# A change to a kernel

A Trainium2 kernel in raw Bass. Each change is traced through the code before it is run; then its result is given, and at the end why.

## The inputs

From the reference program:

~~~python
D_MODEL = 1024
BATCH = 1
SEQ = 512
DEPTH = 2
CHUNK = 64
HEAD_DIM = 64
ATT_HEADS = 6
ATT_WIDTH = ATT_HEADS * HEAD_DIM
ATT_LEFT_CHUNKS = 8
ATT_BAND = (ATT_LEFT_CHUNKS + 1) * CHUNK
REL_CLIP = 128
CONV_WIDTH = D_MODEL // 4
CONV_KERNEL = 31
RET_HEADS = 6
RET_WIDTH = RET_HEADS * HEAD_DIM
D_MIX = ATT_WIDTH + CONV_WIDTH + RET_WIDTH
D_IN = 3 * ATT_WIDTH + 2 * CONV_WIDTH + 4 * RET_WIDTH
SPLITS = (ATT_WIDTH, 2 * ATT_WIDTH, 3 * ATT_WIDTH,
          3 * ATT_WIDTH + 2 * CONV_WIDTH,
          3 * ATT_WIDTH + 2 * CONV_WIDTH + RET_WIDTH,
          3 * ATT_WIDTH + 2 * CONV_WIDTH + 2 * RET_WIDTH,
          3 * ATT_WIDTH + 2 * CONV_WIDTH + 3 * RET_WIDTH)
D_FF = 4 * D_MODEL
ROPE_BASE = 10000.0
EPS = 1e-6
NEG_INF = -1e30
DEPTH_2 = 1
N_HEADS = 8
V_DIM = 2 * HEAD_DIM
ROPE_THETA = 10000.0
Q_BLOCK = 128
SSM_GROUP = 16
SSM_GROUPS = 32
SSM_WIDTH = SSM_GROUP * SSM_GROUPS
SSM_STATE = 64
DT_MIN = 0.001
DT_MAX = 0.1
D_FF_2 = 2816
CONV_WIDTH_2 = 3
def setup_inputs(seed=0):
    out = dict(first_inputs(seed))
    for name, value in second_inputs(seed + 1).items():
        if name != "x":
            out[name + "_2"] = value
    return out
def setup_inputs(seed=0):
    import zlib
    import numpy as np
    out = dict(_drawn_inputs(seed))
    spreads = {}
    factors = {'norm_mlp_pre': 2.988,
     'norm_mlp_post': 3.139,
     'conv_ln_g': 3.327,
     'conv_ln_b': 3.584,
     'norm1_gain_2': 8.0,
     'q_norm_gain_2': 8.0,
     'k_norm_gain_2': 8.0,
     'lambda_q1_2': 8.0,
     'lambda_k1_2': 8.0,
     'lambda_q2_2': 64.0,
     'lambda_k2_2': 64.0,
     'subln_gain_2': 28.855,
     'ssm_a_re_2': 64.0,
     'ssm_a_im_2': 64.0,
     'ssm_log_dt_2': 64.0,
     'ssm_b_re_2': 64.0,
     'ssm_b_im_2': 64.0,
     'ssm_c_re_2': 64.0,
     'ssm_c_im_2': 64.0,
     'b_glu_2': 36.384,
     'norm2_gain_2': 7.668,
     'conv_b_2': 7.76}
    for name, (base, spread) in spreads.items():
        noise = np.random.default_rng([zlib.crc32(name.encode()), seed]).standard_normal(out[name].shape)
        drawn = base * np.exp(spread * noise) if base else spread * noise
        out[name] = __import__('jax').numpy.asarray(drawn.astype(out[name].dtype))
    for name, factor in factors.items():
        out[name] = (out[name] * factor).astype(out[name].dtype)
    return out
~~~

## The kernel

This version passes the check below. Parts that the changes do not touch are left out, as marked.

~~~python
import itertools
from contextlib import ExitStack
import numpy as np
import concourse.bass as bass
from concourse import mybir
ALU = mybir.AluOpType
ACT = mybir.ActivationFunctionType
AX_X = mybir.AxisListType.X
F32 = mybir.dt.float32
F32R = mybir.dt.float32r
P = 128
T = 512
# ... lines 13 to 611 left out
def products(pe, m, s):
# ... lines 613 to 983 left out
    def hook(p):
# ... lines 985 to 991 left out
        for n in jobs_at(p, ROWS_AT):
            q_rows(n)
        for n in jobs_at(p, COLUMNS_AT):
            q_columns(n)
        for j in jobs_at(p, K_AT):
# ... lines 997 to 1057 left out
    between.append(lambda: o_mean(N_HEADS - 1))
    feature_major(4, ah=m.a_hi, al=m.a_lo, ready=parts_ready)
    feature_major(4, ah=m.a_hi, al=m.a_lo)
    feature_major(4, first=(m.s_hi, m.s_lo), ready=parts_ready)
    feature_major(4, first=(m.s_hi, m.s_lo), first_bank=4)
    def up(g, i):
        if isinstance(g, int) and g == 0:
            first_group(turned=False, mean_at=KD - 2)
        else:
            feature_major(4)
    def down(g, i):
        pe.wait_ge(s["h_lo"], c.up("h_lo", 2))
        feature_major(4, 1, first_bank=4, ah=m.h_hi[i], al=m.h_lo[i], ku=2, parts=2)
    mlp_order(pe, c, up, down, N_UP2, PER_PASS_2)
MEAN_PRE, ROOT_PRE = 6, 6
NEW, NEW_POST = (5, 6, 7), (4, 5, 6, 7)
FACTORS = [((4, 5), 0), ((6, 7), 1), ((4, 5), 2), ((6, 7), 3), ((4, 5), 0), ((6, 7), 1), ((4, 5), 2)]
SUM_OF = (0, 0, 4, 6, 6, 4, 2)
BUSY = (1, 4, 22, 4)
BANKS = dict(cu=(0, 1, 2, 3), aq=(4, 5, 0), ak=(1, 2, 3), av=(0, 1, 2, 3), rq=(0, 1, 2), rk=(0, 1, 2), rv=(0, 1, 2, 3), rg=(0, 1, 2))
TURN_BANKS, O_MEAN = (6, 3), (2,) * (N_HEADS - 1) + (5,)
ATT_STEPS = N_HEADS * NT + 9
GATE_STEPS = [*range(28), 29, 31, 33, 34]
def gate_part(n):
    unit, part = divmod(n, 4)
    within, half = divmod(part, 2) if n < 28 else (part % 2, part // 2)
    return 2 * unit + within, half
def gates_done(i):
    return [gate_part(n)[0] for n, step in enumerate(GATE_STEPS) if step + 1 == i and gate_part(n)[1]]
def head_at(i, lag):
    return (i - lag) // NT if i >= lag and (i - lag) % NT == NT - 1 and (i - lag) // NT < N_HEADS else None
def meant(i):
    return head_at(i, 6)
def normed(i):
    return head_at(i, 7)
def halved(i):
    return head_at(i, 8)
def attention_slots():
    slots, p = [], 0
    for g, (_, _, _, nb) in list(enumerate(IN_GROUPS))[4:]:
        for n in range(2 * (nb or NT)):
            turn = {7: 0, 8: 1, 11: 2, 13: 3, 15: 4, 17: 5}.get(p)
            slots.append((g, n % (nb or NT), n >= (nb or NT), [p], turn))
            p += 1
    g, b, done, steps, turn = slots[-1]
    slots[-1] = (g, b, done, list(range(p - 1, ATTENTION_STEPS + 1)), turn)
    return slots
def swaps(g, b):
    return {(4, 5): [0], (5, 0): [1], (5, 3): [2], (5, 5): [3], (6, 1): [4], (6, 3): [5]}.get((g, b), [])
PAIR_STEPS = B3 * NT
TURN_LAG, VALUE_LAG = 3, 5
ATTENTION_STEPS = 2 * PAIR_STEPS + VALUE_LAG
def scored(i):
    return i // 2 if i % 2 == 0 and i < 2 * PAIR_STEPS else None
def scaled(i):
    return i // 2 if i % 2 == 1 and i < 2 * PAIR_STEPS else None
def turned(i):
    return divmod(i - TURN_LAG, 2) if TURN_LAG <= i < 2 * PAIR_STEPS + TURN_LAG else None
def valued(i):
    return (i - VALUE_LAG) // 2 if i % 2 == 1 and VALUE_LAG <= i < 2 * PAIR_STEPS + VALUE_LAG else None
def attended(i):
    step = valued(i - 1)
    return step // NT if step is not None and step % NT == NT - 1 else None
MEAN, CENTER, VARIANCE, ROOT, SCALE, HIGH, LOW = range(7)
LAG, SCORES = 2, ((4, 5), (0, 1))
NORM_STEPS = {7: [(VARIANCE, 1)], 8: [(ROOT, 1)], 11: [(VARIANCE, 2)], 12: [(ROOT, 2), (SCALE, 1)], 13: [(HIGH, 1)],
              14: [(VARIANCE, 3), (ROOT, 3), (LOW, 1), (SCALE, 2)], 15: [(HIGH, 2)], 16: [(SCALE, 3), (HIGH, 3)],
              17: [(LOW, 2), (LOW, 3)]}
NORM_BANKS = {1: 3, 2: 3, 3: 5}
CONV_NORM = {2: (MEAN, CENTER), 4: (VARIANCE, ROOT), 6: (SCALE,)}
CONV_BANK = 3
Q_SPLIT, CONV_SPLIT = (1, 2, 3), (4, 5)
RETENTION_STEPS = max(NORM_STEPS) + 1
OUT_STEPS = (13, 15, 16, 17)
def pair_done(i):
    return (i - LAG) // NT if LAG <= i < PAIR_STEPS + LAG and (i - LAG) % NT == NT - 1 else None
def norm_steps(i):
    return NORM_STEPS.get(i, [])
def norm_tiles(m, item):
    x = m.qT if item == 2 else m.kT
# ... lines 1138 to 1154 stand in the diff
def in_order(x):
    return x.rearrange("p (n j) -> p j n", j=SUB)
def in_chunks(x):
    return x.rearrange("p (n j) -> p n j", j=SUB)
def state_step(p):
    return [(block, steps.index(p)) for block, steps in enumerate(STATES_AT) if p in steps]
def functions(act, a, m, s):
    c = Counts()
    def x_block(k):
        act.dma_start(m.x[:, k, :], a["x"][k * P:(k + 1) * P, :]).then_inc(s[f"x_loaded{k}"], 16)
    x_block(0)
    x_block(1)
    act.preload_act_table_set(LN_EXP)
    act.dma_start(m.tmul[:], a["tmul"]).then_inc(s["tmul_loaded"], 16)
    bank = m.bank
    unit = [0]
    for i in range(8):
        c.up(f"free{i}")
    def use(*banks):
        for b in banks:
            c.up(f"full{b}")
            c.up(f"free{b}")
    def full(b):
        use(b)
        act.wait_ge(s[f"full{b}"], c.at(f"full{b}"))
    def freed(b):
        act.wait_ge(s[f"free{b}"], c.at(f"free{b}"))
    def link(ins, name="act_step"):
        ins.then_inc(s[name], 1)
        act.wait_ge(s[name], c.up(name))
    def hi(done=None, n=UNIT, dmas=1):
        slot = unit[0] % 2
        unit[0] += 1
        act.wait_ge(s[f"w_loaded{slot}"], c.up(f"w_loaded{slot}", 16 * dmas))
        if done == "half":
            act.wait_ge(s["half_done"], c.up("half_done"))
        elif done is not None:
            act.wait_ge(s[f"full{done}"], c.at(f"full{done}"))
        act.activation(m.w_hi[slot][:, 0:n], m.raw[slot][:, 0:n], ACT.Copy).then_inc(s["w_hi"], 1)
    def evac(b, to, func=ACT.Copy, n=T, **kw):
        full(b)
        act.activation(to, bank[b][:, 0:n], func, **kw).then_inc(s[f"free{b}"], 1)
    def inverse_root(b, y, yy, eps=m.eps):
        full(b)
        link(act.activation(y, bank[b][:], ACT.Ln, bias=eps))
        link(act.activation(y, y, ACT.Exp, scale=-0.5))
        act.activation(yy, y, ACT.Square).then_inc(s["rough_root"], 1)
    def square(n, x):
        if n >= 4:
            act.wait_ge(s["squares_added"], c.at("squares_added") + max(1, n - 4))
        act.activation(m.squares[n % 4][:], x, ACT.Square).then_inc(s["squares_made"], 1)
        if n == KD - 1:
            c.up("squares_added", KD - 2)
    def root(b):
        full(b)
        act.activation(m.std, bank[b][:, 0:NT], ACT.Sqrt, bias=m.eps).then_inc(s[f"free{b}"], 1)
    def half_hi(slot, n):
        cols = slice(n * UNIT // 2, (n + 1) * UNIT // 2)
        act.activation(m.w_hi[slot][:, cols], m.raw[slot][:, cols], ACT.Copy).then_inc(s["w_hi"], 1)
    def post_square(k, x, column=None):
        at = k if column is None else column
        if k:
            act.wait_ge(s["post_squared"], c.at("post_squared"))
        c.up("post_squared")
        act.activation(m.unused[:], x, ACT.Square, accum_out=m.half_sums[:, at:at + 1]).then_inc(s["post_squared"], 1)
    def post_root(lo, hi):
        act.wait_ge(s["post_summed"], c.up("post_summed"))
        act.activation(m.post_std[:, lo:hi], m.post_sum[:, lo:hi], ACT.Sqrt, scale=1.0 / D, bias=m.eps).then_inc(s["post_rooted"], 1)
    def rates():
        par = m.par
        act.activation(par[:, DT, :], m.scol[:, SC["log_dt"]:SC["log_dt"] + NS], ACT.Exp).then_inc(s["param_act"], 1)
        act.wait_ge(s["param_dve"], N_PARAM_MAG)
        act.activation(par[:, MAG, :], par[:, RATE, :], ACT.Exp).then_inc(s["param_act"], 1)
    def directions():
        par = m.par
        act.wait_ge(s["param_dve"], N_PARAM_ARG)
        act.activation(par[:, SIN, :], par[:, SIN_ARG, :], ACT.Sin, scale=-TWO_PI).then_inc(s["param_act"], 1)
        act.activation(par[:, COS, :], par[:, COS_ARG, :], ACT.Sin, scale=-TWO_PI, bias=m.half_pi).then_inc(s["param_act"], 1)
    def turn_tables():
        act.wait_ge(s["param_dve"], N_PARAM_TABLE)
# ... lines 1235 to 1557 left out
    def jobs(p):
        for n in jobs_at(p, ROWS_AT):
            evac(7, m.q_rows[:])
        for j in jobs_at(p, K_AT):
# ... lines 1562 to 1566 left out
        for j in jobs_at(p, PARTNER_AT):
            fetch_partner(j)
        for n in jobs_at(p, COLUMNS_AT):
            use(7)
        if p == COLUMN_ROOT_AT:
# ... lines 1572 to 1738 left out
def arithmetic(dve, m, s):
# ... lines 1740 to 1755 left out
    def wait(name, k=1):
# ... lines 1757 to 2136 left out
        step(dve.tensor_tensor(flat(k + 1, 0), flat(k + 1, 0), part, ALU.subtract))
        step(dve.tensor_tensor(flat(k + 1, 1), flat(k, 0), bank[5][:], ALU.mult))
        step(dve.tensor_tensor(part, flat(k, 1), bank[4][:], ALU.mult))
        step(dve.tensor_tensor(flat(k + 1, 1), flat(k + 1, 1), part, ALU.add))
    at(N_PARAM_B)
    dve.sem_inc(s["free4"], 1)
    dve.sem_inc(s["free5"], 1)
    dve.wait_ge(s["x_parked"], 16)
    for x in m.state:
        ins = dve.memset(x[:, :, 0:1], 0.0)
    link(ins)
    def states(blk, stage):
        w0, w1, w2, w3 = (x[:] for x in m.w)
        sin, cos = m.sin_n[blk][:], m.cos_n[blk][:]
        if stage == 0:
            dve.wait_ge(s["turned"], blk + 1)
            for b in QUAD:
                full(b)
            re, im = (m.quad[:, :, part * P:(part + 1) * P] for part in range(2))
            by_strip = lambda x: x.rearrange("p (q n) -> p q n", q=4)
            dve.tensor_tensor(by_strip(w0), re, by_strip(cos), ALU.mult).then_inc(s["dve_step"], 1)
            c.up("dve_step")
            dve.tensor_tensor(by_strip(w2), re, by_strip(sin), ALU.mult)
            dve.tensor_tensor(by_strip(w1), im, by_strip(sin), ALU.mult)
            link(dve.tensor_tensor(by_strip(w3), im, by_strip(cos), ALU.mult))
            for b in QUAD:
                dve.sem_inc(s[f"free{b}"], 1)
            link(dve.tensor_tensor(w0, w0, w1, ALU.add))
            link(dve.tensor_tensor(w1, w3, w2, ALU.subtract))
        if stage == 1:
            for q in range(4):
                mag = par[:, MAG_SUB, 4 * blk + q:4 * blk + q + 1].to_broadcast([P, N_SUB])
                for w in (w0, w1):
                    z = w[:, q * N_SUB:(q + 1) * N_SUB]
                    ins = dve.tensor_tensor_scan(z, mag, z, 0.0, ALU.mult, ALU.add)
            link(ins)
        if stage == 2:
            z0, z1, z2, sin, cos = (x.rearrange("p (q n) -> p q n", q=4)[:, :, 0:N_SUB - 1] for x in (w0, w1, w2, sin, cos))
            xr, xi = (x[:, :, 1:N_SUB] for x in m.state)
            dve.tensor_tensor(xr, z0, cos, ALU.mult)
            link(dve.tensor_tensor(z2, z1, sin, ALU.mult))
            dve.tensor_tensor(xr, xr, z2, ALU.subtract).then_inc(s["state_ready"], 1)
            dve.tensor_tensor(xi, z0, sin, ALU.mult)
            wait("state_ready")
            link(dve.tensor_tensor(z2, z1, cos, ALU.mult))
            link(dve.tensor_tensor(xi, xi, z2, ALU.add), "state_ready")
    def skip(q):
        full(6)
        dve.scalar_tensor_tensor(m.uT[:, q, :], m.uT[:, q, :], m.scol[:, SC["d"] + q:SC["d"] + q + 1], bank[6][:],
                                 ALU.mult, ALU.add).then_inc(s["free6"], 1)
        freed(6)
        dve.sem_inc(s["skip_added"], 1)
    def q_columns(n):
        full(7)
        eps = m.eps_col.rearrange("p (j t) -> p j t", j=1).to_broadcast([P, 8, NT])
        mean = bank[7][:, 0:8 * NT].rearrange("p (j t) -> p j t", t=NT)
        dve.scalar_tensor_tensor(m.q_mean[:, n], eps, 1.0 / P, mean, ALU.mult, ALU.add).then_inc(s["free7"], 1)
        freed(7)
        dve.sem_inc(s["q_columns"], 1)
        c.up("q_columns")
    def column_root():
        root, power = m.q_scale[:], m.q_power[:]
        wait("rough_root")
        link(dve.tensor_tensor(power, power, m.q_mean[:], ALU.mult))
        link(dve.scalar_tensor_tensor(root, power, 3.0, root, ALU.subtract, ALU.mult))
        link(dve.tensor_scalar(root, root, -0.5 * 0.125, None, ALU.mult), "q_columns")
    def rotate(j):
        x, partner = (m.q2 if j < KD else m.k2)[:, j % KD, :], m.partner[j % 2][:]
        wait(f"partner{j % 2}", 4 * 16)
        dve.tensor_tensor(partner, partner, m.sin, ALU.mult).then_inc(s["dve_step"], 1)
        c.up("dve_step")
        link(dve.tensor_tensor(x, x, m.cos, ALU.mult))
        link(dve.tensor_tensor(x, x, partner, ALU.add), "q_ready" if j < KD else "dve_step")
    def k_block(j):
        root, x = m.q_root[j % 2][:], m.k2[:, j, :]
        use(7)
        refine(7, root, m.q_square[j % 4][:], eps=0.0)
        dve.sem_inc(s["q_normed"], 1)
        rotate(KD + j)
        link(dve.scalar_tensor_tensor(x, x, -0.5, root, ALU.mult, ALU.mult), "q_ready")
    def jobs(p):
        for j in jobs_at(p, ROTATE_AT):
            rotate(j)
        if p == COLUMN_ROOT_AT + 2:
            column_root()
        for j in jobs_at(p, K_AT):
            k_block(j)
    for p in range(32):
        if p % 8 >= 4:
            use(p % 4)
        if p == SHORT_AT:
            use(6)
        if p - 1 in SUMS_OUT_AT:
            skip(SUMS_OUT_AT.index(p - 1))
        for n in jobs_at(p, COLUMNS_OUT_AT):
            use(7)
            q_columns(n)
        for block, stage in state_step(p):
            states(block, stage)
        jobs(p)
    for p in range(V2_AT[0], PROJ_AT + 8):
        if p - 1 in SUMS_OUT_AT:
            skip(SUMS_OUT_AT.index(p - 1))
        if p == GELU_AT + 2:
            for b in range(4):
                low(in_chunks(m.u_lo[:, b, :]), in_time(m.uT[:, b, :]), in_chunks(m.u_hi[:, b, :]), "h_hi", "h_lo")
        for g in range(2):
            if p == V2_AT[g] + 4:
                use(*V2_BANKS[g])
        if p == GLU_AT + 4:
            for b, of in enumerate(GLU_BANKS):
                use(of)
                freed(of)
                g = in_time(m.uT[:, b, :])
                dve.tensor_tensor(g, g, in_chunks(m.gate[:, b, :]), ALU.mult).then_inc(s["glu_ready"], 1)
            for b in range(4):
                low(in_chunks(m.g_lo[:, b, :]), in_time(m.uT[:, b, :]), in_chunks(m.g_hi[:, b, :]), "h_hi", "h_lo")
            dve.wait_ge(s["h_lo"], c.at("h_lo"))
            dve.sem_inc(s["glu_done"], 1)
        if p >= PROJ_AT:
            use(PROJ_BANKS[(p - PROJ_AT) % 4])
        jobs(p)
    wait("table_loaded", 5 * 16)
    dve.wait_ge(s["lam_exp"], 1)
    link(dve.tensor_tensor(m.lam[:, 4:5], m.lam[:, 2:3], m.lam[:, 3:4], ALU.subtract))
    link(dve.tensor_scalar(m.lam[:, 4:5], m.lam[:, 4:5], LAM_INIT, -1.0, ALU.add, ALU.mult))
    n_steps = N_HEADS * NT
    c.up("gate_ready", 8)
    def gate_ssm(k):
        wait("gate_ready")
        link(dve.tensor_tensor(m.ssm[:, k, :], m.ssm[:, k, :], m.gate[:, k % 4, :], ALU.mult))
    for i in range(ATT_STEPS):
        if i < n_steps:
            n = (i % NT + 1) * P
            h = i // NT
            for comp in range(2):
                at_ = 2 * (i % 2) + comp
                full(4 + comp)
                dve.tensor_tensor_reduce(m.att[4 * comp + i % 4][:, 0:n], bank[4 + comp][:, 0:n], m.mask[:, T - n:T],
                                         m.q_scale[:, h // 4, 4 * comp + h % 4, i % NT:i % NT + 1], 3.0e38,
                                         ALU.add, ALU.min, m.nmax[:, at_:at_ + 1]).then_inc(s[f"free{4 + comp}"], 1)
        for blk in gates_done(i):
            if blk >= 12:
                gate_ssm(blk - 12)
            full(blk % 2)
            gate = m.gates[:, blk, :] if blk < 8 else m.gate[:, blk % 4, :]
            dve.tensor_tensor(gate, bank[blk % 2][:], m.rrow[:], ALU.mult).then_inc(s[f"free{blk % 2}"], 1)
        if 1 <= i <= n_steps:
            n = ((i - 1) % NT + 1) * P
            k = 2 * ((i - 1) % 2)
            wait("probs", 2)
            link(dve.reciprocal(m.rcp[:, k:k + 2], m.rowsum[:, k:k + 2]))
            link(dve.tensor_scalar(m.rcp[:, k + 1:k + 2], m.rcp[:, k + 1:k + 2], m.lam[:, 4:5], None, ALU.mult))
            p0, p1 = (m.att[4 * comp + (i - 1) % 4][:, 0:n] for comp in range(2))
            link(dve.tensor_scalar(p0, p0, m.rcp[:, k:k + 1], None, ALU.mult))
            dve.scalar_tensor_tensor(p0, p1, m.rcp[:, k + 1:k + 2], p0, ALU.mult, ALU.add).then_inc(s["probs_scaled"], 1)
        if 3 <= i < n_steps + 3:
            use(TURN_BANKS[i % 2])
        if 4 <= i < n_steps + 4 and (i - 4) % NT == NT - 1:
            use(7)
        if normed(i) is not None:
            h = normed(i)
            use(O_MEAN[h])
            refine(O_MEAN[h], m.o_root[:], m.o_square[:])
            link(dve.scalar_tensor_tensor(m.q2[:, h, :], m.q2[:, h, :], m.lam[:, 5:6], m.o_root[:], ALU.mult, ALU.mult), "o_normed")
        if halved(i) is not None:
            h = halved(i)
            low(m.a_lo[:, h, :], m.q2[:, h, :], m.a_hi[:, h, :], "act_hi", "act_lo")
    for k in range(4, KD):
# ... lines 2306 to 2349 left out
        before = not isinstance(g, int) or g
# ... lines 2351 to 2454 left out
~~~

## The check

Each version is built for the chip and then run in the instruction-level simulator with its race detector on. The run must end, and the outputs must be finite and agree with the reference within bounds. A version can fail by a data race, a semaphore race, a deadlock, NaN or inf, wrong values, a read of memory that it has not written, or a refusal by the build. The simulator fills memory that was never written with NaN and refuses most reads of bytes that still belong to an earlier tile.

## Change 1, to the kernel above

~~~diff
--- before.py
+++ after.py
@@ -1138,17 +1138,17 @@
     return x[:, 0, :], x[:, 1, :]
 QUAD = (4, 5, 6, 7)
 ROWS_AT, COLUMNS_AT, COLUMN_ROOT_AT = (10, 18), (11, 19), 20
-COLUMNS_OUT_AT = (9, 19)
+COLUMNS_OUT_AT = (11, 19)
 K_AT = (22, 24, 26, 28, 30, 36, 38, 42)
 PARTNER_AT = (6, 7, 10, 11, 14, 15, 18, 19, 21, 23, 24, 26, 29, 34, 36, 40)
-ROTATE_AT = (8, 9, 12, 13, 16, 17, 20, 21)
+ROTATE_AT = (11, 12, 12, 13, 16, 17, 20, 21)
 def jobs_at(p, at):
     return [n for n, q in enumerate(at) if q == p]
 V2_AT, GLU_AT, PROJ_AT = (32, 44), 40, 52
 V2_BANKS, GLU_BANKS, PROJ_BANKS = ((0, 1, 2, 3), (1, 2, 3, 0)), (4, 5, 6, 0), (1, 2, 3, 0)
 SHORT_AT = 6
 SUMS_IN_AT, SUMS_OUT_AT = (8, 12, 16, 20), (14, 18, 22, 26)
-STATES_AT = ((8, 9, 11), (12, 13, 15), (16, 17, 19), (20, 21, 23))
+STATES_AT = ((8, 9, 11), (12, 13, 15), (16, 17, 19), (20, 21, 22))
 GELU_AT = 32
 def in_time(x):
     return x.rearrange("p (j n) -> p n j", j=SUB)
~~~

### Trace

1. The hunk, in order. `COLUMNS_OUT_AT` goes from (9, 19) to (11, 19): DVE's read of bank 7 in `q_columns(0)`, with `full7`, `free7` and `q_columns`. `ROTATE_AT` starts (11, 12, 12, 13) in place of (8, 9, 12, 13): `rotate(0)` and `rotate(1)`, with `m.q2`, `m.partner[0]`, `m.partner[1]`, `partner0`, `partner1` and `q_ready`. `STATES_AT[3]` ends in 22 in place of 23: `states(3, 2)`, with `m.w`, `m.state` and `state_ready`.

2. Bank 7 bookkeeping. DVE takes bank 7 in `states(0, 0)` at p=8 through QUAD, then in `use(7)` for the rows and `full(7)` for the columns, then in `states(1, 0)` at p=12. Moved from 9 to 11, the column read still lies between 8 and 12. `use(7)` counts the rows' round, evacuated by ScalarE with `evac(7, m.q_rows[:])`, and `q_columns` counts the next. The order of rounds is state, rows, columns, state, as before, so the `full7` and `free7` counts do not shift. At p=19 nothing changes.

3. Rotation order. `jobs_at(11)` gives [0], `jobs_at(12)` gives [1, 2], `jobs_at(13)` gives [3], then 4, 5, 6 and 7 follow at 16, 17, 20 and 21. Rotations still run 0 to 7, so `wait("partner0", 64)` is met in the order 0, 2, 4, 6 and `partner1` in 1, 3, 5, 7. `q_ready` rises in the same order. Each rotation's last add is linked, and the product that increments `dve_step` unwaited is covered by the next link's count on that semaphore.

4. Do the first normalisation sums need rotated q? ROWS_AT[0] is 10 and `rotate(2)` and `rotate(3)` already stood at 12 and 13 in the passing code. The rows for the first group thus cannot depend on all four rotations. No printed reader needs `q_mean` earlier.

5. Partner buffers. ScalarE calls `fetch_partner(2)` at p=10 into the buffer that `rotate(0)` reads, and `fetch_partner(3)` at p=11 into that of `rotate(1)`. Formerly the rotations stood at 8 and 9. Can ScalarE now wait in a circle? The wait inside `fetch_partner` is among the left-out lines. If it waits for the rotation, ScalarE at 10 waits for DVE at 11, and DVE there waits first for PE's columns at p=11. Those need the rows of PE p=10, evacuated by ScalarE. In `jobs` of ScalarE the ROWS loop stands before the PARTNER loop, so the evacuation at p=10 is issued before the blocking fetch. That arc closes.

6. What else could PE need before columns 11? It needs the weights of its product, whose high parts come from ScalarE's `hi`, with two slots by `slot = unit[0] % 2`. Where `hi` stands relative to `jobs` is left out. The passing code already had `rotate(1)` at p=9 behind `q_columns(0)`, which waited for PE's columns at 11. `fetch_partner(3)` at ScalarE 11 therefore already depended on PE 11. The new chain is one step tighter: ScalarE 10 on PE 11.

7. The next arc: ScalarE 11 waits on `rotate(1)` at DVE 12. There `states(1, 0)` runs first and waits for `turned` >= 2 and for banks 4 to 7, filled for block 1 around SUMS_IN_AT[1] = 12. PE must reach 12 while ScalarE stands at 11. With two weight slots, one unit prepared ahead suffices; with none, this is a cycle. The printed lines fix neither, and this stays the open risk.

8. Does an overlap of temporaries arise? The moved `rotate` calls use only `q2`, `m.partner`, `m.cos` and `m.sin`; `states` uses `m.w`, `m.state`, banks 4 to 7 and tables. `states(1, 0)` ends in linked operations before the rotations at 12. No shared bytes are visible.

9. `states(3, 2)` at 22. Stage 1 runs at 21 and ends in `link(ins)`. The last scan's completion covers the earlier ones in the FIFO, as before. At p=22 the stage precedes `column_root` and `k_block(0)`. It waits only on DVE's own semaphores, and `state_ready` still rises after block 2's at 19. `skip(3)` at p=27 is later. This move makes state available earlier and closes.

10. Weighing. Counts, bank rounds and values hold. The riskiest new access is the refill of `m.partner[0]` against the later `rotate(0)`; its ordering hangs on a left-out wait, and the rows-first order in ScalarE's `jobs` opens the visible arc. A hang through the missing weight lookahead is the main alternative. The forecast leans narrowly to a pass.

Verdict before the run: it passes the check (chance of passing: 56 in 100).

### Result

The version failed with a data race.

~~~text
RaceCondition: Single-core race (core 0)
WRITE(state0_141) without proper synchronization with prior op READ(state0_141) which is PE instruction #5911, but this WRITE is only synchronized with PE instructions through #5852.
Prior Instruction I-6467 :  PE Matmult out=[dt.float32@bank4_set+1408:[[2048, 32], [1, 128]]] in=[dt.float32@state0_141_set:[[512, 128], [1, 128]], dt.float32@ctab_end0_134_set+256:[[512, 128], [1, 32]]] start_tensor_calc=False stop_tensor_calc=False tile_size=(128, 32) tile_position=(0, 0) 
Current Instruction I-13629 : DVE TensorTensor wait:S[q_ready]>=8 out=[dt.float32@state0_141_set+1:[[512, 128], [128, 4], [1, 127]]] in=[dt.float32@w0_137_set:[[512, 128], [128, 4], [1, 127]], dt.float32@cos_n3_151_set:[[512, 128], [128, 4], [1, 127]]] op=AluOpType.mult 
~~~

## Trying a fix

DVE's write of `state0` with `cos_n3`, the first product of `states(3, 2)`, is ordered behind PE only through #5852, while PE #5911 still reads `state0`. That matmul's output offset 1408 is 2 * 512 + 384, hence bank 6, the bank of the sums; likely it is block 2's sum. In the passing code the stages 2 of blocks 1 to 3 stand at 15, 19 and 23, and `skip` runs first in those steps because p - 1 is 14, 18 or 22. Its `full(6)` waits for the previous block's sum. Moving the last stage to 22 puts it before `skip(2)`; the printed wait, `q_ready` >= 8, is only DVE's own from `rotate(7)`. A repair must put the write behind `skip(2)`. `SUMS_OUT_AT` likely also times other engines, so the faulty 22 returns to 23.

~~~diff
--- before.py
+++ after.py
@@ -1149,5 +1149,5 @@
 SHORT_AT = 6
 SUMS_IN_AT, SUMS_OUT_AT = (8, 12, 16, 20), (14, 18, 22, 26)
-STATES_AT = ((8, 9, 11), (12, 13, 15), (16, 17, 19), (20, 21, 22))
+STATES_AT = ((8, 9, 11), (12, 13, 15), (16, 17, 19), (20, 21, 23))
 GELU_AT = 32
 def in_time(x):
~~~

At 23 `skip(2)` waits for bank 6 before `states(3, 2)` writes, so the state reads of block 2 are over, as for blocks 1 and 2 before it. The column and rotation moves stay. They add no count, and the run evidently got past steps 11 and 12, since the reported write follows `rotate(7)`. The remaining risk is a later race or a hang hidden behind this one, in the left-out partner fetches; that weighs little. Chance of passing: 91 in 100.

The patched version passed the check.

The run confirms that `states(3, 2)` at 23 is ordered and that the moved column read and rotations pass beside it; the patched version was not run on a chip. The patch cures the fault and gives up the early last stage. "must put the write behind `skip(2)`" is too strong: any wait on DVE before the write that covers PE's last read of the old states would do. Other users of `SUMS_OUT_AT` were guessed. PE's sums and its increments of `full6` are in left-out lines, so that #5911 belongs to block 2's sum is inferred from the bank and the order of the stages. At 23 the write also stands behind `column_root` and `k_block(0)`, and the run does not separate their waits from that of `skip(2)`.

## Why change 1 failed

`m.state` is a single pair of tiles with no block index, so a write needs a wait that covers PE's last read. Before the change, a wait made for a PSUM bank supplied it. The Trainium skill's architecture overview says engines run in parallel and synchronize only through semaphores, so a chip could overwrite block 2's states before PE reads them. Whether the timing would hit is not run.

The trace in hindsight. Step 9 went wrong. It found that `states(3, 2)` "waits only on DVE's own semaphores" and concluded that the move "makes state available earlier and closes". It looked at the data the stage needs and never asked who still reads the old `m.state`. It mentioned `skip(3)` at 27 but passed over `skip(2)` at 23, the wait that the move jumps.

Step 8 compared only `rotate` with `states`; what it says of them is not contradicted, but it does not bear on PE's reads of `m.state`. Step 10 went wrong too: it named the `m.partner[0]` refill as the riskiest access and leaned to a pass, while the race was on `m.state`. The possible hang of step 7 does not occur in the simulator: the patched version keeps the moved `COLUMNS_OUT_AT` and `ROTATE_AT` and ends.

To carry over. When a write that reuses a buffer is moved earlier on its engine, list each other engine's last read of the old contents and check that a wait covering that read, even one made for another buffer such as a PSUM bank, still comes before the write.
